# A change to a kernel

A Trainium2 kernel in raw Bass. Each change is traced through the code before it is run; then its result is given, and at the end why.

## The inputs

From the reference program:

~~~python
D_MODEL = 2048
BATCH = 1
SEQ = 256
DEPTH = 1
MIX_WIDTH = D_MODEL
HEAD_DIM = 128
ATTN_WIDTH = MIX_WIDTH // 2
ATTN_HEADS = ATTN_WIDTH // HEAD_DIM
POOL_WIDTH = MIX_WIDTH - ATTN_WIDTH
POOL_WINDOWS = (2, 4, 8, 16)
POOL_GROUPS = len(POOL_WINDOWS)
POOL_GROUP_WIDTH = POOL_WIDTH // POOL_GROUPS
IN_WIDTH = 3 * ATTN_WIDTH + POOL_WIDTH
MOBA_BLOCK = 256
MOBA_TOPK = 3
Q_CHUNK = 64
REL_BUCKETS = 32
REL_MAX_DIST = 1024
D_FF = 256 * ((8 * D_MODEL // 3 + 255) // 256)
CONV_WIDTH = 3
EPS = 1e-6
NEG = -1e30
DEPTH_2 = 2
N_META = 16
GRID_W = 64
EPS_2 = 1e-5
N_EVEN = (DEPTH_2 + 1) // 2
N_ODD = DEPTH_2 // 2
SSD_HEAD_DIM = 64
SSD_WIDTH = D_MODEL
SSD_HEADS = SSD_WIDTH // SSD_HEAD_DIM
SSD_GROUPS = 8
SSD_STATE = 128
SSD_GN = SSD_GROUPS * SSD_STATE
SSD_CONV = 5
SSD_CONV_CH = SSD_WIDTH + 2 * SSD_GN
CHUNK = 128
CONV_WIDTH_2 = D_MODEL
CONV_KERNEL = 31
IN_E = sum(IN_E_SIZES)
OUT_E = SSD_WIDTH + CONV_WIDTH_2
NA_HEAD_DIM = 64
NA_WIDTH = D_MODEL
NA_KH = 8
NA_KW = 16
def setup_inputs(seed=0):
    out = dict(first_inputs(seed))
    for name, value in second_inputs(seed + 1).items():
        if name != "x":
            out[name + "_2"] = value
    return out
def setup_inputs(seed=0):
    import zlib
    import numpy as np
    out = dict(_drawn_inputs(seed))
    spreads = {}
    factors = {'attn_norm_g': 3.832,
     'q_norm_g': 8.0,
     'k_norm_g': 8.0,
     'ffn_norm_g': 3.633,
     'conv_b': 7.642,
     'e_norm_g_2': 3.909,
     'e_conv_b_2': 3.938,
     'e_ssd_norm_g_2': 6.029,
     'e_dw_b_2': 8.0,
     'e_ln_g_2': 8.0,
     'e_ln_b_2': 8.0,
     'o_norm_g_2': 8.0,
     'o_rpb_2': 8.0,
     'final_norm_g_2': 22.183,
     'e_D_2': 64.0}
    for name, (base, spread) in spreads.items():
        noise = np.random.default_rng([zlib.crc32(name.encode()), seed]).standard_normal(out[name].shape)
        drawn = base * np.exp(spread * noise) if base else spread * noise
        out[name] = __import__('jax').numpy.asarray(drawn.astype(out[name].dtype))
    for name, factor in factors.items():
        out[name] = (out[name] * factor).astype(out[name].dtype)
    return out
~~~

## The kernel

This version passes the check below. Parts that the changes do not touch are left out, as marked.

~~~python
from contextlib import ExitStack
import concourse.bass as bass
import numpy as np
from concourse import mybir
P = 128
D = 2048
KT = D // P
META = 16
SEQ = 256
TOK = META + SEQ
HEADS = 8
FF = 5632
# ... lines 13 to 15 left out
LEAD = 3
EPS1, EPS2 = 1e-6, 1e-5
# ... lines 18 to 21 left out
NK, NR, NC, NS = 176, 88, 40, 44
# ... lines 23 to 30 left out
PHASES = {
    "pin": (4, 4, 2), "qkv": (4, 12, 6), "mix": (8, 4, 2), "up": (44, 4, 2), "down": (8, 12, 2),
    "dt": (1, 4, 1), "xbc": (1, 8, 4), "ssd": (3, 24, 12), "ssd6": (1, 12, 6), "ssd7": (1, 4, 2), "glu": (8, 12, 6), "outa": (4, 8, 4),
    "outb": (8, 4, 2), "na": (16, 8, 4), "naout": (8, 4, 2),
}
def first(phase, what):
    n = 0
    for name, shape in PHASES.items():
# ... lines 39 to 59 left out
        self.phase, self.i, self.j, self.k, self.pair, self.add = phase, i, j, k, pair, add
    def at(self, per, extra):
        n = per * self.add + extra
        return self.pair * (2 * per) + n if not isinstance(self.pair, int) else 2 * per * self.pair + n
    def shifted(self, n):
        return Slot(self.phase, self.i, self.j + 12 * n, self.k + 6 * n, self.pair, self.add + n)
def slots(pair):
    return [Slot("ssd", pair, 12 * n, 6 * n, pair, n) for n in range(2)]
SLOT6, SLOT7 = Slot("ssd6", 0, 0, 0, 0, 6), Slot("ssd7", 0, 0, 0, 0, 7)
def program(nc, io):
    ctx = ExitStack()
    with ctx:
        base = 16512
        arena = [base]
        def at(name, cols, dtype=F32, offset=None):
            size = 2 if dtype == BF16 else 4
            shape, n = [P, cols], cols * size
            if offset is None:
                offset = arena[0]
                arena[0] += -(-n // 32) * 32
            return nc.alloc_sbuf_tensor_at(name, shape, dtype, offset=offset)
        raw = [at(f"raw{s}", CW) for s in range(RING)]
        whi = [at(f"whi{s}", CW, F32R) for s in range(RING)]
        wlo = [at(f"wlo{s}", CW, F32R) for s in range(RING)]
        x = at("x", KT * TOK)
        xhl = at("xhl", 2 * KT * TOK, F32R)
        xh, xl = xhl[:, 0:KT * TOK], xhl[:, KT * TOK:2 * KT * TOK]
        Y = arena[0]
        Y2 = Y + FT * SEQ * 4
        arena[0] = Y2 + FT * SEQ * 4
        vec = at("vec", NVEC)
        ident = at("ident", P)
        ones = at("ones", P)
        tri = at("tri", 2 * DW, BF16)
        cmask = at("cmask", 4 * 2 * NC)
        rs = [at(f"rs{n}", TOK) for n in range(2)]
        sq = at("sq", 2 * TOK)
        acc = at("acc", TOK)
# ... lines 98 to 103 stand in the diff
        ug = at("ug", SEQ + 2, F32, U)
        uv = at("uv", SEQ + 2, F32, U + 1056)
        cg = at("cg", SEQ, F32, U + 2112)
        cv = at("cv", SEQ, F32, U + 3136)
        a = Y + 16 * SEQ * 4
        b = Y2 + 16 * SEQ * 4
        praw = at("praw", 8 * TOK, F32, a)
        pa = at("pa", 8 * TOK, F32, a + 8704)
        pb = at("pb", 6 * TOK, F32, a + 2 * 8704)
        poolw = [at("poolw0", 4 * SEQ, F32, a + 23936), at("poolw1", 4 * SEQ, F32, b + 24576)]
        btab = at("btab", HEADS * 384, F32, b)
        onehot = at("onehot", 384, F32, a + 8704)
        browt = at("browt", 384, F32, a + 2 * 8704)
        qk = at("qk", 512, F32, b + 12288)
        qkn = at("qkn", 512, F32, b + 14336)
        sqq = at("sqq", 512, F32, b + 16384)
        vq = at("vq", 512, F32, b + 18432)
        nq = at("nq", 512, F32, b + 20480)
        vt = at("vt", SEQ, F32, b + 22528)
        vr = at("vr", 2 * P, F32, b + 23552)
        xsq = [at(f"xsq{n}", 8 * TOK, F32, (Y, Y2)[n]) for n in range(2)]
        sc = at("sc", 384, F32, U)
        pts = at("pts", 384, F32, U + 1536)
        sm = at("sm", 8, F32, U + 3072)
        yah = at("yah", KT * TOK, F32R, Y)
        yal = at("yal", KT * TOK, F32R, Y + 17408)
        zb = at("zb", KT * TOK, F32, Y + 34816)
        uc = at("uc", KT * TOK, F32, Y + 52224)
        ybh = at("ybh", KT * TOK, F32R, Y + 52224)
        ybl = at("ybl", KT * TOK, F32R, Y + 34816)
        w = Y + 69632
        s0 = Y + 34816
# ... lines 136 to 152 left out
        za = [nv, nt]
# ... lines 154 to 184 left out
        bank = [ctx.enter_context(nc.psum_tensor(f"bank{n}", [P, 512], F32)) for n in range(8)]
# ... lines 186 to 192 left out
        def sem(name):
            if name not in sems:
                sems[name] = ctx.enter_context(nc.semaphore(name))
            return sems[name]
        for s_ in range(RING):
            sem(f"raw_in{s_}")
        def chunk(phase, i, j):
            return i * PHASES[phase][1] + (first(phase, 1) + j)
        def turn(phase, i, j):
            return i * (PHASES[phase][1] // RING) + (first(phase, 1) + j) // RING
        def tile(phase, i, k):
            return i * PHASES[phase][2] + (first(phase, 2) + k)
# ... lines 205 to 210 left out
        class Chain:
            def __init__(self, eng, name):
                self.eng, self.sem, self.base = eng, sem(name), 0
                self.begin()
            def begin(self, i=0, per=0, start=0):
                self.i, self.per, self.start, self.k = i, per, start, 0
# ... lines 217 to 224 left out
            def link(self, ins):
                self.mark(ins)
                self.wait()
            def end(self, n=1):
                assert self.per in (0, self.k), f"{self.k} steps, not {self.per}"
                self.base += n * self.k
                self.begin()
# ... lines 232 to 245 left out
        ALL_FROM, ALL_TO = turn("xbc", 0, 0) + 1, turn("outb", 0, 0) + 1
# ... lines 247 to 250 left out
        def _(sp):
# ... lines 252 to 261 left out
            def stream(phase, weights, tiles, per_tile, width=CW, first_tile=0):
                n, chunks, _ = PHASES[phase]
                def body(i):
                    for j in range(chunks):
                        c = j % per_tile
                        wide = min(width, weights.shape[2] - c * width)
                        load(phase, i, j, weights, tiles, first_tile + j // per_tile, c * width, wide)
                if n == 1:
                    body(0)
                else:
                    with sp.Fori(0, n) as i:
                        body(i)
# ... lines 274 to 304 left out
            with sp.Fori(2, 8) as i:
# ... lines 306 to 313 left out
            stream("up", io["w_up"], 2, 2)
            rpb_row(1)
            stream("down", io["w_down"], 2, 6)
# ... lines 317 to 328 left out
            stream("outb", io["w_outb"], 2, 2)
            sp.wait_ge(sem("nrows_out"), 16 * 7)
            with sp.Fori(0, NPAIR) as i:
# ... lines 332 to 345 left out
            with sp.Fori(2, 8) as i:
# ... lines 347 to 354 left out
        def _(pool):
# ... lines 356 to 438 left out
            def split(phase, i, j, lead=LEAD):
                s = (j + lead) % RING
                pool.wait_ge(sem("hi_done"), chunk(phase, i, j) + (lead + 1))
                nc.gpsimd.tensor_tensor(wlo[s][:, :], raw[s][:, :], whi[s][:, :].bitcast(F32),
                                        SUB).then_inc(sem("lo_done"), 1)
            pool.wait_ge(sem("lo_done"), chunk("glu", 0, 0) + (LEAD + RING))
            with pool.Fori(0, 8) as i:
                for j in range(12):
                    split("glu", i, j)
            with pool.Fori(0, 4) as i:
                for j in range(8):
                    split("outa", i, j)
            with pool.Fori(0, 8) as i:
                for j in range(4):
                    split("outb", i, j)
            pool.wait_ge(sem("mask_in"), 32)
            pool.wait_ge(sem("btr_in"), 128)
            def by_row(t_, o, from_, n):
                return t_[:, o:o + NK].rearrange("p (r n) -> p r n", r=4)[:, :, from_:from_ + n]
# ... lines 458 to 462 left out
            with pool.Fori(0, NPAIR) as i:
                pool.wait_ge(sem("btr_in"), i * 128 + 128)
                pool.wait_ge(sem("btm_free"), i + 1)
                for h in range(2):
                    raw_ = btr[:, 192 * h:192 * h + 192].rearrange("p (r n) -> p r n", r=4)
                    for b_ in range(2):
                        m_ = cmask[:, 4 * NC * b_:4 * NC * (b_ + 1)].rearrange("p (r n) -> p r n", r=4)
                        from_ = raw_[:, :, (8, 0)[b_]:(8, 0)[b_] + NC]
                        ins = G.tensor_tensor(by_row(btm, (2 * h + b_) * NK, (4, 0)[b_], NC), from_, m_, ADD)
                    ins.then_inc(sem("btr_free"), 1)
        @block.scalar
        def _(act):
            def table(n):
                nc.scalar.add_instruction(mybir.InstLoadActFuncSet(
                    name=nc.get_next_instruction_name(), act_func_set_id=n,
                    engine=mybir.EngineType.Activation, ins=[], outs=[]))
            EXP_LN, SILU, EXP_TANH, SIGMOID = 6, 18, 0, 2
            table(EXP_LN)
            A = nc.scalar
            ch = Chain(act, "act_steps")
            def split(phase, i, j, lead=LEAD):
                s = (j + lead) % RING
                act.wait_ge(sem(f"raw_in{s}"), turn(phase, i, j + lead) * 16 + 16)
                act.wait_ge(sem("chunk_done"), chunk(phase, i, j) + (lead + 1))
                A.copy(whi[s][:, :], raw[s][:, :]).then_inc(sem("hi_done"), 1)
            def evacuated(phase, i, k):
                act.wait_ge(sem("bank_free"), tile(phase, i, k) + 3)
            def gained(i, k):
                A.activation(tok(result, k, i, 2, 0, SEQ, SEQ), tok(x, k, i, 2, META, SEQ), ACT.Identity,
                             scale=vcol("g_final", k, i, 2)).then_inc(sem("gained"), 1)
            def square(src, k, n):
# ... lines 494 to 508 stand in the diff
                            k = j // half
                            evacuated(phase, i, k)
                            square(tok(x, k, i, 2, 0, TOK), k, i * 2 + (16 * ph + k))
                            if phase == "naout":
                                gained(i, k)
                if phase == "naout":
# ... lines 515 to 520 stand in the diff
                ch.end()
            def first_hi(j):
                act.wait_ge(sem(f"raw_in{j}"), 16)
                A.copy(whi[j][:, :], raw[j][:, :]).then_inc(sem("hi_done"), 1)
            def scaled_hi(q):
                act.wait_ge(sem(f"x_in{q}"), 16)
                for n in range(4 * q, 4 * q + 4):
                    A.activation(xh[:, n * TOK:n * TOK + TOK], x[:, n * TOK:n * TOK + TOK], ACT.Identity,
                                 scale=vcol("g_attn", n)).then_inc(sem("xh_ready"), 1)
            def squares(q):
                m = 4 * (q % 2) * TOK
                A.activation(xsq[q // 2][:, m:m + 4 * TOK], x[:, 4 * q * TOK:4 * (q + 1) * TOK],
                             ACT.Square).then_inc(sem("sq_done"), 4)
            act.wait_ge(sem("raw_first"), 16)
            A.copy(whi[0][:, 0:CW // 2], raw[0][:, 0:CW // 2]).then_inc(sem("hi_first"), 1)
            act.wait_ge(sem("vec_in"), 16)
            scaled_hi(0)
            act.wait_ge(sem("raw_in0"), 16)
            A.copy(whi[0][:, CW // 2:CW], raw[0][:, CW // 2:CW]).then_inc(sem("hi_done"), 1)
            for q in range(1, 4):
                scaled_hi(q)
                first_hi(q)
            split("pin", 0, 1)
            squares(0)
            squares(1)
            split("pin", 0, 2)
            squares(2)
            squares(3)
            split("pin", 0, 3)
            split("pin", 1, 0)
            norm(0)
            split("pin", 1, 1)
            ch.end()
            def probs(h):
                act.wait_ge(sem("sc_ready"), h)
                A.activation(sc[:, 0:P], sc[:, 0:P], ACT.Exp, bias=sm[:, 0:1],
                             accum_out=sm[:, 2:3])
                A.activation(sc[:, P:384], sc[:, P:384], ACT.Exp, bias=sm[:, 1:2],
                             accum_out=sm[:, 3:4]).then_inc(sem("exp_done"), 1)
            def probs_out(h):
                act.wait_ge(sem("pt_done"), h)
                A.copy(pts[:, :], bank[5][:, 0:384]).then_inc(sem("pts_ready"), 1)
            def rsqrt(h):
                act.wait_ge(sem("vq_ready"), h)
                ch.link(A.activation(nq[:, :], vq[:, :], ACT.Ln))
                A.activation(nq[:, :], nq[:, :], ACT.Exp, scale=-0.5).then_inc(sem("r0q"), 1)
            def pool_hi(g):
                act.wait_ge(sem("pool_mm"), g + 1)
                for half in range(2):
                    n = 2 * g + half
                    ins = A.activation(fh[:, (8 + n) * SEQ:(9 + n) * SEQ],
                                       bank[7][:, half * SEQ:half * SEQ + SEQ], ACT.Identity,
                                       scale=vcol("pool_scale", n))
                ins.then_inc(sem("pool_hi"), 1)
            def qkv(i, before=True, pooled=False):
                for j in range(12):
# ... lines 577 to 581 left out
                    if jj == 4:
                        evacuated("qkv", i, 3 * m + 1)
                        A.activation(sqq[:, :], qk[:, :], ACT.Square).then_inc(sem("sqq_ready"), 1)
                    if jj == 5:
                        if attn:
                            probs_out(i * 2 + m)
                        rsqrt(i * 2 + (m + 1))
                    if pooled and jj in (1, 4):
                        pool_hi(2 * m + jj // 4)
            split("pin", 1, 2)
            split("pin", 1, 3)
            with act.Fori(2, 4) as i:
                for j in range(4):
                    split("pin", i, j)
            ch.begin()
            qkv(0, False)
            ch.end()
            with act.Fori(1, 3) as i:
                ch.begin(i, 2, 1)
                qkv(i)
            ch.end(2)
            qkv(3, pooled=True)
            ch.end()
            for j in range(4):
                split("mix", 0, j)
                if j == 2:
                    probs(8)
            split("mix", 1, 0)
            probs_out(8)
            for n in range(4):
                evacuated("mix", n // 2, n % 2)
                square(tok(x, n % 2, n // 2, 2, 0, TOK), n % 2, 16 + n)
                if n < 3:
                    split("mix", 1, n + 1)
            act.wait_ge(sem("vec_in2"), 16)
            residual("mix", 1)
            split("up", 0, 0)
# ... lines 619 to 628 stand in the diff
                        evacuated("up", i, k)
                        A.activation(c[:, :], u[:, 0:SEQ], ACT.Identity,
                                     bias=vcol("ffn_conv", 4 * k + 3, i, 8),
                                     scale=vcol("ffn_conv", 4 * k, i, 8)).then_inc(sem("tap_done"), 1)
                    if j == 2:
# ... lines 634 to 642 stand in the diff
            norm(2)
            ch.end()
            split("dt", 0, 2)
            split("dt", 0, 3)
            split("xbc", 0, 0)
            act.wait_ge(sem("dt_abs"), 1)
            A.activation(ea[0:64, 0:1], vcol("a_log", rows=64), ACT.Exp)
            A.activation(dtb[0:64, :], dta[0:64, :], ACT.Exp, scale=-1.0).then_inc(sem("dt_exp"), 1)
            def cast(S, j):
                split(S.phase, S.i, S.j + j)
            def tap_x(S, q):
                evacuated(S.phase, S.i, S.k + 2 + q)
                A.activation(c5[q][:, :], pad5[q][:, 0:TOK], ACT.Identity, bias=vslot("conv5", S, 24, 24 + 6 * q + 5),
                             scale=vslot("conv5", S, 24, 24 + 6 * q)).then_inc(sem("c5_begun"), 1)
            def silu_x(S, q):
                act.wait_ge(sem("c5_ready"), S.at(4, 4 + q + 1))
                gate(cx[(S.add + 1) % 2][q][:, :], c5[q][:, :], ACT.Silu, "cx_ready")
            def relu(S, k):
                act.wait_ge(sem(f"bc_in{2 * k + 1}"), S.at(16, 16))
                if not (isinstance(S.pair, int) and S.at(1, 0) == 0):
                    act.wait_ge(sem("y_done"), S.at(4, 2 * k))
                for h in range(2):
                    for n, (rows, o, w_) in enumerate(SEGS):
                        t0 = h * TOK + FROM[1][n]
                        ins = A.activation(eb[k][0:rows, h * DW + o:h * DW + o + w_], bc[2 * k + 1][0:rows, t0:t0 + w_],
                                           ACT.Relu, scale=-1.0,
                                           bias=ncol(acsr, n * 64 + 32 + 2 * k + h + 4 * S.add, S.pair, 8, rows))
                ins.then_inc(sem("folded"), 1)
            def exps(S, v):
                k, d = divmod(v, 2)
                act.wait_ge(sem(("clamped", "folded")[d]), S.at(2, k + 1))
                e_ = (ef, eb)[d][k][:, :].rearrange("p (h n) -> p h n", h=2)
                A.activation(e_[:, :, 0:416], e_[:, :, 0:416], ACT.Exp, scale=(1.0, -1.0)[d])
                A.activation(e_[0:16, :, 416:DW], e_[0:16, :, 416:DW], ACT.Exp,
                             scale=(1.0, -1.0)[d]).then_inc(sem("e_done"), 1)
# ... lines 678 to 683 left out
            def slot(S, begin=False, end=False):
# ... lines 685 to 688 left out
                if begin:
                    cast(S, 2)
                silu_x(p, 3)
                if begin:
                    table(EXP_TANH)
# ... lines 694 to 698 left out
                    table(SILU)
# ... lines 700 to 702 left out
                if not begin:
# ... lines 704 to 724 left out
                table(EXP_TANH)
# ... lines 726 to 731 left out
                table(SILU)
# ... lines 733 to 743 left out
            table(SILU)
# ... lines 745 to 753 left out
            for n, S in enumerate(slots(0)):
                slot(S, begin=n == 0)
            with act.Fori(1, 3) as i:
# ... lines 757 to 760 left out
            table(SIGMOID)
# ... lines 762 to 773 left out
            with act.Fori(1, 8) as i:
# ... lines 775 to 778 left out
            table(EXP_LN)
# ... lines 780 to 783 left out
            def deviation(n):
                act.wait_ge(sem("ln_diff"), n + 1)
                act.wait_ge(sem("ln_acc"), n + 1)
                A.activation(lsq[:, n % 2 * TOK:n % 2 * TOK + TOK], uc[:, n * TOK:n * TOK + TOK],
                             ACT.Square).then_inc(sem("ln_sq"), 1)
            def swish(n):
                act.wait_ge(sem("lt_ready"), n + 1)
                A.activation(le[n % 2], lt[n % 2][:, :], ACT.Silu, bias=vcol("ln_b", n),
                             scale=vcol("ln_g", n)).then_inc(sem("le_ready"), 1)
# ... lines 793 to 795 left out
            for c in range(4, 32):
# ... lines 797 to 799 left out
                if c == 12:
                    norm(4)
                    ch.end()
                    table(SILU)
                for n in swishes.get(c, ()):
                    swish(n)
            table(EXP_LN)
            residual("outb", 4)
# ... lines 808 to 810 left out
            def nprobs(i, m):
                act.wait_ge(sem("nsc_ready"), i * 4 + (m - 3))
                A.activation(nsc[m][:, :], nsc[m][:, :], ACT.Exp, bias=nst[:, m:m + 1],
                             accum_out=nst[:, 4 + m:5 + m]).then_inc(sem("nexp_done"), 1)
            def nprobs_out(i, h):
                act.wait_ge(sem("npt_done"), i * 2 + (h - 1))
                A.copy(nps[h][0:NR, :], bank[3 + 2 * h][0:NR, :]).then_inc(sem("nps_ready"), 1)
            def nvalues_in(i):
                act.wait_ge(sem("nvt_done"), i)
                A.copy(nvr[0:NR, :], bank[2][0:NR, :]).then_inc(sem("nvr_ready"), 1)
# ... lines 821 to 835 left out
            table(EXP_TANH)
            na(0, False)
            with act.Fori(1, NPAIR) as i:
# ... lines 839 to 844 left out
            table(EXP_LN)
# ... lines 846 to 857 left out
        def _(pe):
# ... lines 859 to 864 left out
            def product(phase, i, j, k, mh, ml, kts, width, off, n, start, stop, to=None, done=True,
# ... lines 866 to 871 left out
                for n_, kt in enumerate(kts):
                    r, o = kt % (4 if phase == "dt" else 8), kt * width + off
                    wh, wl = whi[s][:, r * P:r * P + P], wlo[s][:, r * P:r * P + P]
                    head, last = start and n_ == 0, stop and n_ == len(kts) - 1
                    if wide and phase in ("mix", "down", "naout"):
                        both = pb_[:, 0:2 * n].rearrange("p (t n) -> p t n", t=2)
                        if not last:
                            T.matmul(both, wh, halves(mh, ml, o, n), start=head, stop=False)
                        ins = T.matmul(out, wl, mh[:, o:o + n], start=False, stop=False)
                        if last:
# ... lines 882 to 885 left out
                    ins = T.matmul(out, wl, mh[:, o:o + n], start=False, stop=last)
# ... lines 887 to 892 left out
            def norm(n, cols=TOK):
                T.matmul(bank[2][:, 0:cols], ones[:, :], acc[:, 0:cols], start=True,
                         stop=True).then_inc(sem("ss_done"), 1)
# ... lines 896 to 980 left out
            with pe.Fori(1, 3) as i:
# ... lines 982 to 1010 left out
            with pe.Fori(3, 8) as i:
# ... lines 1012 to 1016 left out
            stream_x("up", 0, 0, META, SEQ)
            pe.wait_ge(sem("xs_ready"), 16 + 16)
            stream_x("up", 0, 1, META, SEQ)
            pe.wait_ge(sem("acc_done"), 2 + 32)
            norm(1)
            stream_x("up", 0, 2, META, SEQ)
            stream_x("up", 0, 3, META, SEQ)
            with pe.Fori(1, 44) as i:
                for j in range(4):
                    stream_x("up", i, j, META, SEQ)
            with pe.Fori(0, 8) as i:
                for j in range(12):
                    kts = ktiles(j, 6, FT)
                    pe.wait_ge(sem("f_ready"), kts[-1] + 1)
                    product("down", i, j, j // 6, fh, fl, kts, SEQ, 0, SEQ, j % 6 == 0, j % 6 == 5)
# ... lines 1032 to 1041 left out
            for d in range(2):
                for n, from_ in enumerate(BLOCKS[d]):
                    o = (3 * d + n) * 64
                    T.transpose(bank[3][0:BK[n], o:o + 64], dtx[0:64, from_:from_ + BK[n]], ident[0:64, 0:64])
                    ins = T.transpose(bank[4][0:BK[n], o:o + 64], acs[0:64, from_:from_ + BK[n]],
# ... lines 1047 to 1084 left out
            def slot(S, begin=False, end=False):
# ... lines 1086 to 1089 left out
                if begin:
                    similarity(S)
                chunk_(2)
                if begin:
# ... lines 1094 to 1096 left out
                if not begin:
# ... lines 1098 to 1107 left out
                if begin:
# ... lines 1109 to 1111 left out
                if not begin:
# ... lines 1113 to 1118 left out
            for n, S in enumerate(slots(0)):
                slot(S, begin=n == 0)
            with pe.Fori(1, 3) as i:
# ... lines 1122 to 1127 left out
            with pe.Fori(1, 8) as i:
# ... lines 1129 to 1133 left out
            def outa(i, begin=False, spread=False):
                for j in range(8):
                    k = j // 2
                    if j % 2 == 0:
                        if not begin:
                            pe.wait_ge(sem("bank_free"), tile("outa", i, k) - 1)
                        elif k < 2:
# ... lines 1141 to 1143 left out
                    if begin and j == 3:
# ... lines 1145 to 1147 left out
                    if spread and j == 3:
                        pe.wait_ge(sem("lacc_ready"), 1)
                        T.matmul(bank[2][:, 0:TOK], ones[:, :], lacc[:, :], start=True,
                                 stop=True).then_inc(sem("ss_done"), 1)
            outa(0, True)
            outa(1, spread=True)
            with pe.Fori(2, 4) as i:
                outa(i)
            with pe.Fori(0, 8) as i:
                for j in range(4):
                    pe.wait_ge(sem("yb_ready"), 8 + 8 * (j % 2))
                    product("outb", i, j, j // 2, ybh, ybl, ktiles(j), TOK, 0, TOK, j % 2 == 0,
# ... lines 1160 to 1211 left out
            with pe.Fori(2, NPAIR) as i:
# ... lines 1213 to 1241 left out
            def last_products(i, last=False):
                for j in range(4):
                    if j % 2 == 0:
                        pe.wait_ge(sem("bank_free"), tile("naout", i, j // 2) + 1)
                    if last and j == 3:
                        pe.wait_ge(sem("acc_done"), 2 + 95)
                        T.matmul(bank[2][:, META:TOK], ones[:, :], acc[:, META:TOK], start=True, stop=False)
                    product("naout", i, j, j // 2, oh, ol, ktiles(j), SEQ, 0, SEQ, j % 2 == 0,
                            j % 2 == 1, wide=not last or j < 2)
            with pe.Fori(3, 7) as i:
                last_products(i)
            last_products(7, last=True)
            pe.wait_ge(sem("sq_done"), 96)
            T.matmul(bank[2][:, META:TOK], ones[:, :], sq[:, TOK + META:2 * TOK], start=False,
                     stop=True).then_inc(sem("ss_done"), 1)
        @block.vector
        def _(dve):
            V = nc.vector
            ch = Chain(dve, "vector_steps")
            dve.sem_inc(sem("lo_done"), RING)
            dve.sem_inc(sem("bank_free"), 2)
            dve.sem_inc(sem("acc_done"), 2)
            dve.sem_inc(sem("ln_acc"), 2)
            dve.sem_inc(sem("btm_free"), 1)
            def split(phase, i, j, lead=LEAD):
                s = (j + lead) % RING
                dve.wait_ge(sem("hi_done"), chunk(phase, i, j) + (lead + 1))
                V.tensor_tensor(wlo[s][:, :], raw[s][:, :], whi[s][:, :].bitcast(F32),
                                SUB).then_inc(sem("lo_done"), 1)
            def freed(phase, i, k, ins):
                ins.then_inc(sem("bank_free"), 1)
                dve.wait_ge(sem("bank_free"), tile(phase, i, k) + 3)
            def scaled(phase, i, j, k, out, r, n=TOK, roff=0):
                wait_chunk_done(dve, phase, i, j)
                freed(phase, i, k, V.tensor_tensor(out, pbank(phase, k)[:, 0:n],
                                                   r[:, roff:roff + n], MUL))
            def both(src, hi_, lo_, gain):
                ch.link(V.tensor_scalar(hi_, src, gain, None, MUL))
                return V.scalar_tensor_tensor(out=lo_, in0=src, scalar=gain, in1=hi_.bitcast(F32),
                                              op0=MUL, op1=SUB)
            def both_of(src, hi_, lo_):
                ch.link(V.tensor_scalar(hi_, src, 1.0, None, MUL))
                return V.tensor_tensor(lo_, src, hi_.bitcast(F32), SUB)
            def add_square(k, n):
                dve.wait_ge(sem("sq_done"), n + 1)
                dve.wait_ge(sem("acc_done"), n + 2)
                V.tensor_tensor(acc[:, :], acc[:, :], sq[:, k * TOK:k * TOK + TOK],
                                ADD).then_inc(sem("acc_done"), 1)
            def newton(out, var, r0, t):
                ch.link(V.tensor_tensor(t, r0, r0, MUL))
                ch.link(V.scalar_tensor_tensor(out=t, in0=t, scalar=-0.5, in1=var, op0=MUL, op1=MUL))
                ch.link(V.scalar_tensor_tensor(out=out, in0=t, scalar=1.5, in1=r0, op0=ADD, op1=MUL))
            def norm_begin(n, e, from_=0):
                dve.wait_ge(sem("ss_done"), n + 1)
# ... lines 1296 to 1306 stand in the diff
                V.tensor_tensor(wlo[j][:, :], raw[j][:, :], whi[j][:, :].bitcast(F32),
                                SUB).then_inc(sem("lo_done"), 1)
            def scaled_lo(lo_, hi_):
                for n in range(lo_, hi_):
                    o = slice(n * TOK, n * TOK + TOK)
                    dve.wait_ge(sem("xh_ready"), n + 1)
                    V.scalar_tensor_tensor(out=xl[:, o], in0=x[:, o], scalar=vcol("g_attn", n),
                                           in1=xh[:, o].bitcast(F32), op0=MUL,
                                           op1=SUB).then_inc(sem("xs_ready"), 1)
            def pin(n):
                wait_chunk_done(dve, "pin", n // 2, (2, 3)[n] if n < 2 else n % 2 * 2 + 1)
                freed("pin", n // 2, n % 2, V.tensor_tensor(
                    praw[:, n * TOK + META:n * TOK + TOK], pin_bank[n][:, 0:SEQ], rs[0][:, META:TOK], MUL))
            dve.wait_ge(sem("hi_first"), 1)
            V.tensor_tensor(wlo[0][:, 0:CW // 2], raw[0][:, 0:CW // 2], whi[0][:, 0:CW // 2].bitcast(F32),
                            SUB).then_inc(sem("lo_first"), 1)
            dve.wait_ge(sem("vec_in"), 16)
            dve.wait_ge(sem("x_in0"), 16)
            scaled_lo(0, 4)
            dve.wait_ge(sem("hi_done"), 1)
            V.tensor_tensor(wlo[0][:, CW // 2:CW], raw[0][:, CW // 2:CW], whi[0][:, CW // 2:CW].bitcast(F32),
                            SUB).then_inc(sem("lo_done"), 1)
            for q in range(1, 4):
                dve.wait_ge(sem(f"x_in{q}"), 16)
                scaled_lo(4 * q, 4 * q + 4)
                first_lo(q)
            split("pin", 0, 1)
            a_, b_ = xsq[0], xsq[1]
            dve.wait_ge(sem("sq_done"), 8)
            ch.mark(V.tensor_tensor(a_[:, 0:4 * TOK], a_[:, 0:4 * TOK], a_[:, 4 * TOK:8 * TOK], ADD))
            split("pin", 0, 2)
            dve.wait_ge(sem("sq_done"), 16)
# ... lines 1339 to 1345 left out
            norm_begin(0, EPS1)
# ... lines 1347 to 1369 left out
            def softmax_in(h):
                dve.wait_ge(sem("scores_done"), h)
                if isinstance(h, int):
                    bias = btab[:, (h - 1) * 384:h * 384]
                else:
                    bias = btab[:, bass.ds(h * 384 - 384, 384)]
                ch.link(V.scalar_tensor_tensor(out=sc[:, :], in0=bank[3][:, 0:384],
                                               scalar=float(P) ** -0.5, in1=bias, op0=MUL, op1=ADD))
# ... lines 1378 to 1402 left out
            def variance(h):
                dve.wait_ge(sem("ssq_done"), h)
                V.tensor_scalar(vq[:, :], bank[2][:, :], 1.0 / P, EPS1, MUL,
# ... lines 1406 to 1447 left out
            with dve.Fori(1, 3) as i:
                ch.begin(i, 12, 1)
                qkv(i)
            ch.end(2)
            qkv(3, pooled=True)
            ch.end()
            split("mix", 0, 0)
            normalized(8)
            head_out(7)
            split("mix", 0, 1)
            values_in(8)
            softmax_in(8)
            split("mix", 0, 2)
            softmax_out(8)
            split("mix", 0, 3)
            split("mix", 1, 0)
            head_out(8)
            ch.end()
            def residual(phase, ph, off, n, gain=None):
                ch.link(V.memset(acc[:, :], 0.0))
                ch.end()
                def finish(i, j, k, from_, ready):
                    landed(i, j, k, from_, ready)
                    add_square(k, i * 2 + (16 * ph + k))
                def landed(i, j, k, from_, ready, halves=2):
                    wait_chunk_done(dve, phase, ready, j)
                    xt = tok(x, k, i, 2, off, n)
                    if phase != "outb" and halves == 2:
                        ch.link(V.tensor_tensor(xt, from_[:, n:2 * n], xt, ADD))
                    freed(phase, i, k, V.tensor_tensor(xt, from_[:, 0:n], xt, ADD))
                    if gain:
# ... lines 1479 to 1488 stand in the diff
                        elif j % half == half - 1:
                            finish(i, j, j // half, pbank(phase, j // half), i)
                if phase == "naout":
                    landed(0, 3, 0, pbank(phase, 0), 0)
                    split(phase, 1, 0)
                    add_square(0, 16 * ph)
                    landed(0, 0, 1, pbank(phase, 1), 1)
                    split(phase, 1, 1)
                    add_square(1, 16 * ph + 1)
                    landed(1, 1, 0, bank[2], 1)
                    split(phase, 1, 2)
                    add_square(0, 16 * ph + 2)
                    split(phase, 1, 3)
                    finish(1, 3, 1, bank[3], 1)
                    ch.end()
                    with dve.Fori(2, 7) as i:
                        ch.begin(i, 2, 2)
                        body(i)
                    ch.end(5)
                    body(7, last=True)
                    ch.end()
                elif phase == "mix":
                    for n_ in range(4):
                        finish(n_ // 2, n_, n_ % 2, (bank[0], bank[1], bank[2], bank[7])[n_], 1)
                        if n_ < 3:
                            split(phase, 1, n_ + 1)
                    ch.end()
                    with dve.Fori(2, 8) as i:
# ... lines 1517 to 1525 stand in the diff
            dve.wait_ge(sem("mask_in"), 32)
            residual("mix", 1, META, SEQ, "g_ffn")
            ch.mark(V.memset(ug[:, 0:2], 0.0))
            ch.link(V.memset(uv[:, 0:2], 0.0))
            split("up", 0, 0)
            norm(1, rs[1], EPS1)
            ch.end()
            def taps(u, c, k, i):
                dve.wait_ge(sem("tap_done"), i * 2 + (k + 1))
                ch.link(V.scalar_tensor_tensor(out=c[:, :], in0=u[:, 1:SEQ + 1],
                                               scalar=vcol("ffn_conv", 4 * k + 1, i, 8),
                                               in1=c[:, :], op0=MUL, op1=ADD))
# ... lines 1538 to 1544 stand in the diff
                scaled("up", i, 1, 0, ug[:, 2:SEQ + 2], rs[1], SEQ, META)
                taps(ug, cg, 0, i).then_inc(sem("cg_ready"), 1)
# ... lines 1547 to 1552 stand in the diff
                both_of(cg[:, :], tok(fh, 0, i, 1, 0, SEQ, SEQ),
# ... lines 1554 to 1563 stand in the diff
            norm_begin(2, EPS2)
            split("dt", 0, 2)
            norm_end(2, rs[0])
            ch.link(V.memset(acc[:, :], 0.0))
            split("dt", 0, 3)
            H = slice(0, 64)
            wait_chunk_done(dve, "dt", 0, 3)
            freed("dt", 0, 0, V.tensor_tensor(dtx[H, :], pbank("dt", 0)[H, 0:TOK], rs[0][H, :], MUL))
            ch.link(V.tensor_scalar(dtx[H, :], dtx[H, :], vcol("dt_bias", rows=64), None, ADD))
            ch.link(V.tensor_scalar(dta[H, :], dtx[H, :], -1.0, None, MUL))
            V.tensor_tensor(dta[H, :], dta[H, :], dtx[H, :], MAX).then_inc(sem("dt_abs"), 1)
            split("xbc", 0, 0)
            ch.end()
            def series(first, last):
                for n in range(first, last - 1, -1):
                    ch.link(V.scalar_tensor_tensor(out=dtc[H, :], in0=dtc[H, :], scalar=2.0 / (2 * n + 1),
                                                   in1=dtb[H, :], op0=ADD, op1=MUL))
            def dt_ratio():
                dve.wait_ge(sem("dt_exp"), 1)
                ch.link(V.tensor_scalar(dtc[H, :], dtb[H, :], 2.0, None, ADD))
                ch.link(V.reciprocal(dtc[H, :], dtc[H, :]))
                ch.link(V.tensor_tensor(dta[H, :], dtb[H, :], dtc[H, :], MUL))
            def dt_square():
                ch.link(V.tensor_tensor(dtb[H, :], dta[H, :], dta[H, :], MUL))
                ch.link(V.tensor_scalar(dtc[H, :], dtb[H, :], 2.0 / 17, None, MUL))
                series(7, 7)
            def dt_softplus():
                ch.link(V.scalar_tensor_tensor(out=dtc[H, :], in0=dtc[H, :], scalar=2.0, in1=dta[H, :],
                                               op0=ADD, op1=MUL))
                ch.link(V.scalar_tensor_tensor(out=dtx[H, :], in0=dtx[H, :], scalar=0.0, in1=dtc[H, :],
                                               op0=MAX, op1=ADD))
                ch.link(V.tensor_scalar(dta[H, :], dtx[H, :], ea[H, 0:1], -1.0, MUL, MUL))
# ... lines 1596 to 1663 left out
            def slot(S, begin=False, end=False):
# ... lines 1665 to 1669 left out
                if begin:
# ... lines 1671 to 1748 left out
            for n, S in enumerate(slots(0)):
                slot(S, begin=n == 0)
            ch.end()
            with dve.Fori(1, 3) as i:
                ch.begin(i, 32, 1)
# ... lines 1754 to 1763 left out
            with dve.Fori(0, 8) as i:
                ch.begin(i, 2 * (1 + TAPS + 1 + 1 + 1))
                for m in range(2):
# ... lines 1767 to 1771 left out
                    def tap(n):
# ... lines 1773 to 1778 left out
                        elif n == 1:
# ... lines 1780 to 1823 left out
            norm(3, ars, EPS2)
            ch.link(V.memset(squares, 0.0))
            dve.wait_ge(sem("mean_done"), 1)
            ch.link(V.tensor_scalar(mean, mean, 1.0 / D, None, MUL))
# ... lines 1828 to 1840 left out
            norm(4, lrs, EPS2)
# ... lines 1842 to 1849 left out
            residual("outb", 4, 0, TOK, "g_odd")
            dve.wait_ge(sem("lo_done"), chunk("na", 0, 0) + (LEAD + RING))
            split("na", 0, 0)
            norm(5, rs[1], EPS2)
            rv, rq = nv, nt
# ... lines 1855 to 1893 left out
            def keyed(i, j, k, to, r_):
                wait_chunk_done(dve, "na", i, j)
                from_ = pbank("na", k)
# ... lines 1897 to 1901 left out
                V.tensor_tensor(view(to[:, 0:META], meta), view(from_[:, 0:META], twice), view(r_[:, 0:META], twice), MUL)
                freed("na", i, k, V.tensor_tensor(view(to[:, 4:TOK], rows), view(from_[:, META:TOK], dims),
# ... lines 1904 to 1935 left out
            with dve.Fori(2, NPAIR) as i:
                ch.begin(i, 10, 2)
# ... lines 1938 to 1952 left out
            norm(6, rs[0], EPS2, META)
# ... lines 1954 to 1973 left out
def _layout(i):
# ... lines 1975 to 1997 left out
    g = D // P
    at_dt = 6144
    z_b, v_, g_ = (at_dt + 64 + D * k for k in range(3))
    w_dt = np.concatenate([e_in[:, at_dt:at_dt + 64], np.zeros((D, 64), f)], axis=1)
    glu = [_tiles(e_in[:, o:o + D]) for o in (g_, v_, z_b)]
    glu = np.stack(glu, axis=1).reshape(-1, P, D)
    xbc, z_a = _tiles(e_in[:, D:at_dt])[by_group], _tiles(e_in[:, :D]).reshape(8, 2, P, D)
    w_ssm = np.concatenate([xbc[0]] + [np.concatenate([z_a[s], xbc[s + 1]]) for s in range(7)] + [z_a[7]])
    w_up = np.stack([_tiles(w_up[:, :FF]), _tiles(w_up[:, FF:])], axis=1).reshape(-1, P, D)
# ... lines 2007 to 2017 left out
    tri = np.concatenate([(t_[:, f:f + w_] - s_ - r) * q >= 0
                          for q, blocks, from_ in ((1, BLOCKS[0], FROM[0]), (-1, BLOCKS[1], FROM[1]))
                          for (_, _, w_), s_, f in zip(SEGS, blocks, from_)], axis=1).astype(int)
# ... lines 2021 to 2028 left out
    return {
# ... lines 2030 to 2034 left out
        "w_outa": _tiles(i["e_w_out_2"][0][:D]), "w_outb": _tiles(i["e_w_out_2"][0][D:]),
# ... lines 2036 to 2041 left out
def kernel(**inputs):
# ... lines 2043 to 2053 left out
    return np.ascontiguousarray(y.transpose(2, 1, 0)).reshape(1, SEQ, D)
~~~

## The check

Each version is built for the chip and then run in the instruction-level simulator with its race detector on. The run must end, and the outputs must be finite and agree with the reference within bounds. A version can fail by a data race, a semaphore race, a deadlock, NaN or inf, wrong values, a read of memory that it has not written, or a refusal by the build. The simulator fills memory that was never written with NaN and refuses most reads of bytes that still belong to an earlier tile.

## Change 1, to the kernel above

~~~diff
--- before.py
+++ after.py
@@ -98,6 +98,7 @@
         nv = at("nv", TOK)
         nt = at("nt", TOK)
         corr = at("corr", 64)
+        eps = at("eps", 2)
         U = arena[0]
         fhl = at("fhl", 2 * FT * SEQ, F32R, Y)
         fh, fl = fhl[:, 0:FT * SEQ], fhl[:, FT * SEQ:2 * FT * SEQ]
@@ -494,15 +495,18 @@
                 act.wait_ge(sem("acc_done"), n + 1)
                 A.activation(sq[:, k * TOK:k * TOK + TOK], src, ACT.Square).then_inc(sem("sq_done"), 1)
             def norm(n, from_=0):
-                act.wait_ge(sem("nv_ready"), n + 1)
-                ch.link(A.activation(nt[:, from_:TOK], nv[:, from_:TOK], ACT.Ln))
+                e = 0 if n < 2 else 1
+                act.wait_ge(sem("ones_ready"), 1)
+                act.wait_ge(sem("ss_done"), n + 1)
+                ch.link(A.activation(nt[:, from_:TOK], bank[2][:, from_:TOK], ACT.Ln, scale=1.0 / D,
+                                     bias=eps[:, e:e + 1]))
                 A.activation(nt[:, from_:TOK], nt[:, from_:TOK], ACT.Exp, scale=-0.5).then_inc(sem("r0_ready"), 1)
             def gate(out, src, func, ready, scale=1.0):
                 A.activation(out, src, func, scale=scale).then_inc(sem(ready), 1)
             def residual(phase, ph):
-                def body(i, last=False):
+                def body(i, last=False, begun=False):
                     for j in range(PHASES[phase][1]):
-                        if not (last and j >= PHASES[phase][1] - LEAD):
+                        if not (last and j >= PHASES[phase][1] - LEAD) and not (begun and j == 0):
                             split(phase, i, j)
                         half = PHASES[phase][1] // 2
                         if j % half == half - 1:
@@ -515,6 +519,12 @@
                     with act.Fori(2, 7) as i:
                         body(i)
                     body(7, last=True)
+                elif phase == "down":
+                    body(0, begun=True)
+                    with act.Fori(1, 7) as i:
+                        body(i)
+                    table(EXP_LN)
+                    body(7)
                 else:
                     with act.Fori(2 if phase == "mix" else 0, 8) as i:
                         body(i)
@@ -619,10 +629,12 @@
             norm(1)
             ch.end()
             table(SILU)
-            def up(i, lead=0):
+            def up(i, lead=0, last=False):
                 for j in range(4):
                     if j >= lead:
                         split("up", i, j)
+                    if last and j == 3:
+                        split("down", 0, 0)
                     if j in (1, 3):
                         k = j // 2
                         u, c = ((ug, cg), (uv, cv))[k]
@@ -634,9 +646,9 @@
                         act.wait_ge(sem("cg_ready"), i + 1)
                         gate(nt[:, 0:SEQ], cg[:, :], ACT.Silu, "eg_up")
             up(0, 1)
-            with act.Fori(1, 44) as i:
+            with act.Fori(1, 43) as i:
                 up(i)
-            table(EXP_LN)
+            up(43, last=True)
             residual("down", 2)
             split("dt", 0, 0)
             split("dt", 0, 1)
@@ -1296,11 +1308,14 @@
                 V.tensor_scalar(nv[:, from_:TOK], bank[2][:, from_:TOK], 1.0 / D, e, MUL,
                                 ADD).then_inc(sem("nv_ready"), 1)
             def norm_end(n, out, from_=0):
+                dve.wait_ge(sem("nv_ready"), n + 1)
                 dve.wait_ge(sem("r0_ready"), n + 1)
                 newton(out[:, from_:TOK], nv[:, from_:TOK], nt[:, from_:TOK], acc[:, from_:TOK])
             def norm(n, out, e, from_=0):
                 norm_begin(n, e, from_)
                 norm_end(n, out, from_)
+            V.memset(eps[:, 0:1], EPS1)
+            V.memset(eps[:, 1:2], EPS2)
             V.memset(ones[:, :], 1.0).then_inc(sem("ones_ready"), 1)
             def first_lo(j):
                 dve.wait_ge(sem("hi_done"), j + 1)
@@ -1479,10 +1494,10 @@
                         both(tok(x, k, i, 2, 0, TOK), tok(xh, k, i, 2, 0, TOK),
                              tok(xl, k, i, 2, 0, TOK), vcol(gain, k, i, 2)
                              ).then_inc(sem("xs_ready"), 1)
-                def body(i, last=False):
+                def body(i, last=False, begun=False):
                     half = PHASES[phase][1] // 2
                     for j in range(PHASES[phase][1]):
-                        if phase != "outb" and not (last and j >= PHASES[phase][1] - LEAD):
+                        if phase != "outb" and not (last and j >= PHASES[phase][1] - LEAD) and not (begun and j == 0):
                             split(phase, i, j)
                         if last and phase == "naout" and j == 3:
                             landed(i, j, 1, pbank(phase, 1), i, halves=1)
@@ -1517,9 +1532,16 @@
                         ch.begin(i, 4, 2)
                         body(i)
                     ch.end(6)
+                elif phase == "down":
+                    body(0, begun=True)
+                    ch.end()
+                    with dve.Fori(1, 8) as i:
+                        ch.begin(i, 4, 1)
+                        body(i)
+                    ch.end(7)
                 else:
                     with dve.Fori(0, 8) as i:
-                        ch.begin(i, 2 if phase == "outb" else 4)
+                        ch.begin(i, 2)
                         body(i)
                     ch.end(8)
             dve.wait_ge(sem("vec_in2"), 16)
@@ -1538,7 +1560,7 @@
                 return V.scalar_tensor_tensor(out=c[:, :], in0=u[:, 2:SEQ + 2],
                                               scalar=vcol("ffn_conv", 4 * k + 2, i, 8),
                                               in1=c[:, :], op0=MUL, op1=ADD)
-            def up(i, lead=0):
+            def up(i, lead=0, last=False):
                 if not lead:
                     split("up", i, 0)
                 split("up", i, 1)
@@ -1547,6 +1569,8 @@
                 split("up", i, 2)
                 split("up", i, 3)
                 scaled("up", i, 3, 1, uv[:, 2:SEQ + 2], rs[1], SEQ, META)
+                if last:
+                    split("down", 0, 0)
                 ch.link(taps(uv, cv, 1, i))
                 dve.wait_ge(sem("eg_up"), i + 1)
                 ch.link(V.tensor_tensor(cg[:, :], nt[:, 0:SEQ], cv[:, :], MUL))
@@ -1554,10 +1578,12 @@
                         tok(fl, 0, i, 1, 0, SEQ, SEQ)).then_inc(sem("f_ready"), 1)
             up(0, 1)
             ch.end()
-            with dve.Fori(1, 44) as i:
+            with dve.Fori(1, 43) as i:
                 ch.begin(i, 5, 1)
                 up(i)
-            ch.end(43)
+            ch.end(42)
+            up(43, last=True)
+            ch.end()
             residual("down", 2, META, SEQ, "g_even")
             split("dt", 0, 0)
             split("dt", 0, 1)
~~~

### Trace

1. Hunks in order.
 - `eps = at("eps", 2)` adds 8 bytes, rounded to 32, before `U`; all `U` offsets move by 32.
 - ScalarE `norm` waits `ones_ready` and `ss_done` in place of `nv_ready`, and its Ln reads `bank[2]` with `scale=1.0 / D` and bias `eps[:, e:e + 1]`.
 - ScalarE `residual` gains `begun` and a `down` branch: trip 0, loop 1 to 6, `table(EXP_LN)`, trip 7.
 - ScalarE `up` gains `last`: `split("down", 0, 0)` runs inside trip 43, and the loop ends at 43.
 - VectorE `norm_end` also waits `nv_ready`; two memsets of `eps` precede the memset of `ones`.
 - VectorE `residual` gets a `down` branch with chain starts; `else` keeps `ch.begin(i, 2)`.
 - VectorE `up` mirrors the early split, with `ch.end(42)` and a peeled trip 43.

2. Space and alignment. The growth is 32 bytes per partition. `NVEC`, `CW` and `RING` stand on left-out lines, so the total cannot be formed. The shift keeps 32-byte alignment, and every printed `U` tile is written as `U + constant`, so they move together.

3. Who writes `eps` before ScalarE reads it? `V.memset(eps[:, 0:1], EPS1)` and `V.memset(eps[:, 1:2], EPS2)` write both columns, and the next memset does `.then_inc(sem("ones_ready"), 1)`. VectorE is strict FIFO, but the Trainium skill warns that its DRAIN is not a data-visibility fence. The second wait adds much later evidence: `ss_done` follows a matmul over `acc`, which VectorE writes after many further instructions and waits. Both columns are in place by then. A [128,1] bias in SBUF is a legal pointer operand and the input may lie in PSUM.

4. Are the values the same? VectorE used `1.0 / D, e, MUL, ADD` on `bank[2]`, then ScalarE took Ln of `nv`. Now Ln(bank/D + eps) is one affine. `e = 0 if n < 2 else 1` gives EPS1 for norms 0 and 1. VectorE passes EPS1 for 0 and 1 and EPS2 for 2, 3, 4, 5 and 6. These agree. The Newton step still refines with `nv`, so small rounding differences vanish.

5. Does `nt` suffer from the earlier write? In `up`, `nt[:, 0:SEQ]` is read by VectorE in the product with `cv`. Norm 2 writes `nt` after `ss_done` 3, which needs the down sums, which need `f_ready` 44, incremented after that read. Norm 1 writes before any `eg_up`. Uses of `nt` under the names `za` and `rq` are largely left out; the final sums of norms 3 and 6 come after their products. On VectorE, the new `dve.wait_ge(sem("nv_ready"), n + 1)` restores the order of its own write to `nv` before Newton reads it, which `r0_ready` no longer implies.

6. Can PE overwrite `bank[2]` before ScalarE's Ln? The Exp that increments `r0_ready` follows `ch.link` on the Ln, and `newton` waits `r0_ready`. Anything depending on the resulting row scale is behind the ScalarE read. For norm 2, VectorE runs `split("dt", 0, 2)` between the halves, so PE may get an early `lo_done`; which bank its next products use is on left-out lines. No printed line shows an overwrite.

7. Is the ScalarE read of `bank[2]` ordered with VectorE's read? The two sides are:
 - VectorE: `dve.wait_ge(sem("ss_done"), n + 1)`, then `V.tensor_scalar(nv[:, from_:TOK], bank[2][:, from_:TOK], ...)` with increment of `nv_ready`.
 - ScalarE: `act.wait_ge(sem("ss_done"), n + 1)`, then `A.activation(nt..., bank[2][:, from_:TOK], ACT.Ln, ...)`.
 For n = 0 both are released by the same increment to 1; for n = 1 by 2; for n = 6 by 7. The removed `act.wait_ge(sem("nv_ready"), n + 1)` was what put ScalarE after VectorE, and ScalarE then read SBUF only. Nothing now separates them: `nv_ready` is waited by VectorE alone. Both cover all 128 partitions and 272 columns (256 for norm 6) of one bank. The Trainium skill's PSUM page says that a ScalarE read and a VectorE read of the same bank and quadrant at one time raise a collision and return wrong data, reads against reads included. This is a bank conflict, first at norm 0, whenever the reads overlap.

8. Early `down` split. In trip 43 ScalarE does split 3, then `split("down", 0, 0)`, which waits `chunk_done` for the chunk before the slot's reuse, `up` 43 chunk 3. PE needs for that chunk only the split made at `up` 43, 0, and an earlier bank release. VectorE passes `scaled("up", 43, 3, 1, ...)` before its own down split, and ScalarE's `evacuated("up", 43, 1)` needs only that `freed`. `tap_done` 88 comes after ScalarE's split, and VectorE waits it after its own split. No cycle arises. At j = 2, `cg_ready` 44 precedes VectorE's split 2, so that order also holds. The load of down chunk 3 follows chunks 0 to 2 on the queue, which trip 43 already needed.

9. Counts. `begun and j == 0` skips exactly the split done early on both engines, so `hi_done` and `lo_done` totals are unchanged. The `up` chain has five links: one in each `taps`, one on the second taps result, one product, one in `both_of`. 42 looped trips plus a plain trip give 43. Down has four links: two tiles, each with the half add and `both`. Trip 0 adds 4, then `ch.begin(i, 4, 1)` and `ch.end(7)` add 28. `outb` keeps 2, as its half add is skipped.

10. Table sets. Trips 0 to 6 of `down` now run copy and Square under SILU. The skill names copy among the fillers in every set. It lists Square only in the 1-ULP budget group and does not say that every set holds it. `EXP_LN` is loaded before norm 2, which needs Ln and Exp.

11. Weighing. The `down` reordering closes in counts and waits. The one place without order is step 7: two engines read `bank[2]` on the same semaphore value, at every norm. Its weight depends on whether the detector counts read against read; the skill's rule does. The forecast is a PSUM bank conflict at norm 0. The chief alternative is a pass, if only pairs with a write are judged; the riskiest access would then be ScalarE's `bank[2]` read, closed against later writes by `r0_ready`.

Verdict before the run: it fails with a data race (chance of passing: 46 in 100).

### Result

The version failed with a data race.

~~~text
PsumBankConflict: PSUM bank conflict (core 0): Activation READ(bank2) and the earlier DVE READ(bank2) both use PSUM bank 2, partitions 0-31, and nothing orders them: the earlier instruction is DVE instruction #34 and engine Activation is only synchronized with DVE instructions through #32.
Prior Instruction I-11499 : DVE TensorScalarPtr wait:S[ss_done]>=1 out=[dt.float32@nv_72_set:[[272, 128], [1, 272]]] in=[dt.float32@bank2_set:[[512, 128], [1, 272]], 0.00048828125, 0.000001] op0=AluOpType.mult reverse0=False op1=AluOpType.add reverse1=False apply_transpose=False is_tensor_scalar_addr=False is_scalar_tensor_tensor=False is_tensor_tensor_scan=False negate_second_output=False  update:S[nv_ready]++1
Current Instruction I-1730 : ACT Activation wait:S[ss_done]>=1 out=[dt.float32@nt_73_set:[[272, 128], [1, 272]]] in=[dt.float32@bank2_set:[[512, 128], [1, 272]], dt.float32@eps_75_set:[[2, 128], [1, 1]], 0.00048828125, 0] func=ActivationFunctionType.Ln  update:S[act_steps]++1
~~~

## Trying a fix

Step 7 found this: the message's DVE #34 is the `nv` `tensor_scalar`, the ACT instruction the Ln into `nt`; both wait `ss_done>=1` and read `bank2`, while ACT knows DVE only through #32. A repair must order them; counting the Ln for VectorE keeps `nv_ready` off ScalarE's path.

~~~diff
--- before.py
+++ after.py
@@ -499,6 +499,7 @@
                 act.wait_ge(sem("ones_ready"), 1)
                 act.wait_ge(sem("ss_done"), n + 1)
-                ch.link(A.activation(nt[:, from_:TOK], bank[2][:, from_:TOK], ACT.Ln, scale=1.0 / D,
-                                     bias=eps[:, e:e + 1]))
+                A.activation(nt[:, from_:TOK], bank[2][:, from_:TOK], ACT.Ln, scale=1.0 / D,
+                             bias=eps[:, e:e + 1]).then_inc(sem("norm_read"), 1)
+                act.wait_ge(sem("norm_read"), n + 1)
                 A.activation(nt[:, from_:TOK], nt[:, from_:TOK], ACT.Exp, scale=-0.5).then_inc(sem("r0_ready"), 1)
             def gate(out, src, func, ready, scale=1.0):
@@ -1306,4 +1307,5 @@
             def norm_begin(n, e, from_=0):
                 dve.wait_ge(sem("ss_done"), n + 1)
+                dve.wait_ge(sem("norm_read"), n + 1)
                 V.tensor_scalar(nv[:, from_:TOK], bank[2][:, from_:TOK], 1.0 / D, e, MUL,
                                 ADD).then_inc(sem("nv_ready"), 1)
~~~

The Ln raises `norm_read` on completion, and VectorE reads `bank[2]` only after it, at all seven norms. ScalarE waits the same count before Exp, replacing its chain link; `act_steps` totals shrink through `ch.end()`. Norm 2 cannot deadlock, since ScalarE reaches it before `split("dt", 0, 2)`. Risks are one more semaphore, Square under SILU, and left-out users of `nt` that `nv_ready` formerly ordered. These weigh less than the closed fault. Chance of passing: 73 in 100.

The patched version passed the check.

The run confirms that the patch cures the fault: Ln and the `nv` read are ordered through `norm_read`, and the `act_steps` chain still closes with one link fewer per norm. The patched version was not run on a chip. It gives up only the overlap of the two reads; Exp may still run beside the `nv` computation. The wait on `ss_done` kept in `norm_begin` is now redundant, since `norm_read` implies it.

## Why change 1 failed

The rule is that of the Trainium skill's PSUM page: no two engines may use one bank and quadrant together, reads against reads included. Before the change VectorE alone read the bank at this point, and ScalarE took its input from `nv` in SBUF.

A chip could be harmed too: the page measured this pair of reads raising `PSUM_COLLISION` and mostly returning wrong data when they overlap. This kernel on a chip: not run.

The trace in hindsight. Step 7 decided it. Step 10 is inexact in one clause, without effect on the forecast: the skill also names Square among the activation functions. The recounts of step 9 hold: five links per `up` trip, four per `down` trip, 42 looped trips plus one, and 4 plus 28.

The message settles the doubt of step 11: the checker does judge a read against a read. The patched version keeps the early `down` split, the VectorE chain counts and the table order, so the check accepts them; Square under SILU on a chip remains not run. Steps 2, 5, 6 and 8 leaned in part on left-out lines.

To carry over. When a change moves an engine's input from an SBUF copy to the PSUM bank behind it, list every other engine that reads or writes the same quadrants of that bank, and check that semaphores order each pair of accesses, even when both only read. Two waits on the same producer's count order neither consumer after the other.
